# A change to a kernel

A Trainium2 kernel in raw Bass. Each change is traced through the code before it is run; then its result is given, and at the end why.

## The inputs

From the reference program:

~~~python
D_MODEL = 1024
BATCH = 1
SEQ = 256
DEPTH = 2
CHUNK = 64
SSM_WIDTH = D_MODEL // 4
SSM_GROUP = 16
SSM_GROUPS = SSM_WIDTH // SSM_GROUP
SSM_STATE = 64
GMLP_WIDTH = D_MODEL // 4
GMLP_HEADS = 4
GMLP_HEAD_DIM = GMLP_WIDTH // GMLP_HEADS
GMLP_WINDOW = 128
DIFF_WIDTH = D_MODEL // 2
DIFF_HEADS = 4
DIFF_VDIM = DIFF_WIDTH // DIFF_HEADS
DIFF_QK_DIM = DIFF_VDIM // 2
MIX_WIDTH = SSM_WIDTH + GMLP_WIDTH + DIFF_WIDTH
IN_COLS = SSM_WIDTH + 2 * GMLP_WIDTH + 3 * DIFF_WIDTH
D_FF = ((8 * D_MODEL // 3 + 127) // 128) * 128
CONV_WIDTH = 3
ROPE_THETA = 10000.0
Q_BLOCK = 128
EPS = 1e-6
DEPTH_2 = 1
HEAD_DIM = 64
BRANCH_WIDTH = D_MODEL // 2
A_GROUPS = ((128, 1), (512, 4), (2048, 16))
A_HEADS = BRANCH_WIDTH // HEAD_DIM
B_HEADS = BRANCH_WIDTH // HEAD_DIM
B_KV_HEADS = B_HEADS // 4
M_HEADS = 4
M_HEAD_DIM = BRANCH_WIDTH // M_HEADS
N_MEM = 256
GRID_W = 64
NORM_EPS = 1e-6
NEG_INF = -1e30
N_BRANCHES = 3
A_QKV = 3 * len(A_GROUPS) * A_HEADS * HEAD_DIM
def setup_inputs(seed=0):
    out = dict(first_inputs(seed))
    for name, value in second_inputs(seed + 1).items():
        if name != "x":
            out[name + "_2"] = value
    return out
def setup_inputs(seed=0):
    import zlib
    import numpy as np
    out = dict(_drawn_inputs(seed))
    spreads = {}
    factors = {'ssm_a_re': 64.0,
     'ssm_a_im': 22.256,
     'ssm_log_dt': 25.032,
     'ssm_b_re': 30.064,
     'ssm_b_im': 31.32,
     'ssm_c_re': 30.632,
     'ssm_c_im': 32.224,
     'ssm_b_glu': 46.296,
     'gmlp_v_g': 5.421,
     'gmlp_b_s': 4.666,
     'q_norm_g': 4.05,
     'k_norm_g': 4.53,
     'lambda_k1': 8.0,
     'subln_g': 3.681,
     'ffn_norm_g': 2.832,
     'b_merge_2': 14.395,
     'q_norm_2': 40.289,
     'k_norm_2': 58.074,
     'g_mem_2': 22.798,
     'conv_b': 2.998,
     'g_pre_2': 3.488,
     'w_br_a_2': 8.0,
     'g_post_2': 8.0}
    for name, (base, spread) in spreads.items():
        noise = np.random.default_rng([zlib.crc32(name.encode()), seed]).standard_normal(out[name].shape)
        drawn = base * np.exp(spread * noise) if base else spread * noise
        out[name] = __import__('jax').numpy.asarray(drawn.astype(out[name].dtype))
    for name, factor in factors.items():
        out[name] = (out[name] * factor).astype(out[name].dtype)
    return out
~~~

## The kernel

This version passes the check below. Parts that the changes do not touch are left out, as marked.

~~~python
from contextlib import ExitStack
import math
import numpy as np
import concourse.bass as bass
from concourse import mybir
P = 128
TOK, TT = 256, 2
D, KD = 1024, 8
LAYERS = 2
GROUPS, GCH, STATE = 16, 16, 64
ST = GROUPS * STATE // P
QKD, VD, DH = 64, 128, 4
# ... lines 13 to 20 left out
STEP, NC = 4, 64
# ... lines 22 to 80 left out
def buf(name):
    return BUF[chunk(name)]
# ... lines 83 to 88 left out
COL, NCOL = spans(("are", 16), ("aim", 16), ("ldt", 16), ("gattn", 16), ("gffn", 16), ("dskip", 4),
# ... lines 90 to 92 left out
CST, NCST = spans(("ident", 128), ("cos", 128), ("sin", 128), ("acos", 128), ("asin", 128),
                  ("mdiff", 384))
def build(nc, weights, x, mem, cols, rows, lams, bmerge, consts, amask, bexp, cexp, wst, wglu, out):
    with ExitStack() as ctx:
        def sbt(stack, name, shape, dt=F32):
            return stack.enter_context(nc.sbuf_tensor(name, shape, dt))
        sems = {}
        def sem(name):
            if name not in sems:
                sems[name] = ctx.enter_context(nc.semaphore(name))
            return sems[name]
# ... lines 104 to 116 left out
        cst = sbt(ctx, "cst", [P, NCST])
# ... lines 118 to 134 left out
        def col(name, i=0, n=None):
            a, b = COL[name]
            return colv[:, a + i:(a + i + n) if n else b]
        def row(name, i=0, n=None):
            a, b = ROW[name]
            return rowv[:, a + i:(a + i + n) if n else b]
        def cs(name):
            a, b = CST[name]
            return cst[:, a:b]
        ident = cs("ident")
        skip, ident4 = cs("mdiff")[:, 0:256], cs("mdiff")[:, 256:384]
        def wide(ap, n, dim=1):
            a = ap.unsqueeze(dim)
            shape = list(a.shape)
            shape[dim] = n
            return a.to_broadcast(shape)
# ... lines 151 to 158 left out
        gpw = sbt(one, "gpw", [P, 2, ST, STEP + 1, 32])
# ... lines 160 to 163 left out
        apw = sbt(one, "apw", [P, 2, STEP + 1, 16])
        ptmp = sbt(one, "ptmp", [P, 1024])
        bexr = ptmp[:, 0:512].rearrange("p (c f n) -> p c f n", c=2, f=2)
# ... lines 167 to 171 left out
        chunks = sbt(one, "chunks", [P, NC])
        mix = ExitStack()
        one.enter_context(mix)
        ropeq = sbt(mix, "ropeq", [P, 4, TT, QKD])
        uT = sbt(mix, "uT", [P, 2, STEP, NC])
# ... lines 177 to 180 left out
        kT = sbt(mix, "kT", [P, DH, TOK])
        v_sb = sbt(mix, "v_sb", [P, TT, 512])
        qh = sbt(mix, "qh", [P, 2, TT, 512])
        qn, hsq = qh[:, 0, :, :], qh[:, 1, :, :]
        ug = sbt(mix, "ug", [P, TT, 256])
# ... lines 186 to 191 stand in the diff
        ffs = ExitStack()
        one.enter_context(ffs)
        hth = sbt(ffs, "hth", [P, FT, TOK], F32R)
# ... lines 195 to 230 left out
        PJ = [ctx.enter_context(nc.psum_tensor(f"PJ{i}", [P, TT, 512], F32)) for i in range(2)]
# ... lines 232 to 254 left out
        MAGIC = 12582912.0
# ... lines 256 to 258 left out
        def phase_turns(dve, link, l):
            f, k = phase_scratch(l)
            by_state = f.rearrange("p (s c) -> p s c", s=ST)
            link(dve.tensor_tensor(by_state, wide(sp_[:, 19, 8 * l:8 * l + 8], NC, 2), wide(chunks[:, :], ST), ALU.mult))
            link(dve.tensor_scalar(k, f, MAGIC, None, ALU.add))
            dve.scalar_tensor_tensor(out=f, in0=k, scalar=-MAGIC, in1=f, op0=ALU.add, op1=ALU.subtract).then_inc(sem("turns_ready"), 1)
        def phase_tables(act, l):
# ... lines 266 to 273 left out
            act.activation(k, k, ACT.Square, scale=math.sqrt(2.0)).then_inc(sem("etab_ready"), 1)
            act.wait_ge(sem("etab_ready"), 4 * l + 3)
            act.activation(co, k, ACT.Identity, scale=-1.0, bias=1.0).then_inc(sem("etab_ready"), 1)
        def decay_table(eng, link, l):
            link(eng.memset(decay[:, :, 0:1], 0.0), False)
            link(eng.tensor_copy(decay[:, :, 1:NC], wide(sp_[:, 21, 8 * l:8 * l + 8], NC - 1, 2)))
        def fold_coefficient(eng, link, l, tmp):
            eng.wait_ge(sem("cex_landed"), 16 * (l + 1))
            cr, ci, nci, ncr = (wide(sp_[:, r, 8 * l:8 * l + 8], 32, 2) for r in (9, 10, 11, 12))
            re, im = cex[:, 0, :, :], cex[:, 1, :, :]
            t = tmp[:, 0:256].rearrange("p (s h) -> p s h", s=ST)
            for c, (i0, k0, i1, k1) in enumerate(((re, cr, im, nci), (re, nci, im, ncr))):
                o = gpw[:, c, :, 0, :]
                link(eng.tensor_tensor(o, i0, k0, ALU.mult), False)
                link(eng.tensor_tensor(t, i1, k1, ALU.mult))
                link(eng.tensor_tensor(o, o, t, ALU.add))
        def output_powers(eng, link, l, c, tmp):
            ar, ai = (wide(apw[:, c, 1:STEP + 1, 8 * l:8 * l + 8].rearrange("p t s -> p s t"), 32, 3) for c in range(2))
            cr, nci = (wide(gpw[:, c, :, 0, :], STEP, 2) for c in range(2))
            t = tmp.rearrange("p (s t h) -> p s t h", s=ST, t=STEP)
            i0, k0, i1, k1, op = ((cr, ar, nci, ai, ALU.add), (nci, ar, cr, ai, ALU.subtract))[c]
            o = gpw[:, c, :, 1:STEP + 1, :]
            link(eng.tensor_tensor(o, i0, k0, ALU.mult), False)
            link(eng.tensor_tensor(t, i1, k1, ALU.mult))
            link(eng.tensor_tensor(o, o, t, op))
        def input_powers(eng, link, l, c, x, tmp):
            ar, ai = (wide(apw[:, k, 1:STEP, 8 * l:8 * l + 8].rearrange("p t s -> p s t"), 32, 3) for k in range(2))
            br, bi = (wide(bex[:, k, :, :], STEP - 1, 2) for k in range(2))
            xv = x.rearrange("p (s t h) -> p s t h", s=ST, t=STEP)
            t = tmp[:, 0:ST * 96].rearrange("p (s t h) -> p s t h", s=ST, t=STEP - 1)
            o = xv[:, :, 1:STEP, :]
            i1, k1, op = (bi, ai, ALU.subtract) if c == 0 else (br, ai, ALU.add)
# ... lines 306 to 309 left out
            eng.sem_inc(sem("xpow_ready"), 1)
        @block.sync
# ... lines 312 to 318 stand in the diff
            for p, (nm, j) in enumerate(STREAM):
                if p >= LOADS:
                    sp.wait_ge(pair_used, p - LOADS + 1)
                sp.dma_start(raw[:, p % LOADS, :], weights[FIRST[chunk(nm)] + j]).then_inc(raw_landed[p % LOADS], 16)
                if p == 1:
# ... lines 324 to 330 stand in the diff
                if p == 6:
                    small(ug[:, :, :].rearrange("p t d -> p (t d)"), lams.to_broadcast([P, NLAM]), "lam_landed")
                    small(wsts[:], wst[0], "mixw_landed")
                if p == 8:
                    small(wglus[:], wglu[0], "mixw_landed")
                    small(colv[:, n_par:NCOL], cols[:, n_par:NCOL], "conv_landed")
                if p == FIRST[chunk("up0_0")] + 6:
                    for s in ("glu_done", "sgu_done"):
                        sp.wait_ge(sem(s), 1)
                    small(bexr, bexp[1], "bex_landed")
                    small(cex[:], cexp[1], "cex_landed")
                    small(wsts[:], wst[1], "mixw_landed")
                    small(wglus[:], wglu[1], "mixw_landed")
                if p == FIRST[chunk("up1_2")]:
                    sp.wait_ge(sem("xt_tr"), 8 * 4)
                    for t in range(TT):
                        small(xn[:, t, :], mem[t * P:(t + 1) * P, :], "mem_landed")
                if p == FIRST[chunk("gb")]:
                    sp.wait_ge(pair_used, end_pair("down1_1"))
                    for c in range(TT):
                        for t in range(TT):
                            small(mraw[64 * t:64 * t + 64, 256 * c:256 * c + 256], amask[c::2, TOK * t:TOK * t + TOK], "ma_landed")
                    for t in range(TT):
                        small(mraw[64 * t:64 * t + 64, 512:1024], amask[0::2, 512:1024], "ma_landed")
                if p == FIRST[chunk("up1_0")] + 6:
                    sp.wait_ge(sem("k_terms"), 2 * LAYERS)
                    a, b = CST["cos"][0], CST["asin"][1]
                    for c in range(TT):
                        for t in range(TT):
                            small(cst[64 * t:64 * t + 64, a:b].rearrange("p (k t d) -> p k t d", k=4, t=TT)[:, :, c, :],
                                  consts[c::2, a:b].rearrange("p (k t d) -> p k t d", k=4, t=TT)[:, :, t, :], "tables_landed")
                if p == FIRST[chunk("mg2")]:
                    sp.wait_ge(sem("bm_out"), BH + MH)
                    for c in range(TT):
                        for t in range(TT):
                            small(xpar[c][64 * t:64 * t + 64, :], xres[c::2, t, :], "xpar_landed")
                for i in range(6):
                    if p == (FIRST[chunk("mg1")] + 3 if i < 2 else FIRST[chunk(f"mg{i}")] + 2):
# ... lines 369 to 372 left out
                        small(brow[:, i % 2, :], bmerge[:, 512 * i:512 * i + 512].to_broadcast([P, 512]), f"brow_landed{i % 2}")
            sp.wait_ge(sem("apv_done"), AH * TT // 2)
            small(gpost[:], bmerge[:, 3 * D:4 * D].to_broadcast([P, D]), "gpost_landed")
# ... lines 376 to 404 left out
        def _(pe):
# ... lines 406 to 463 left out
            def project(name, fm=False, xh=xth, xl=xtl, ready=None, pairs=None, order=None, half=None):
                c = chunk(name)
                _, n_k, cw = CHUNKS[c]
                banks = [PJ[BUF[c]][:, 0, :], PJ[BUF[c]][:, 1, :]]
                per = 1024 // cw
                for j in (range(PAIRS[c]) if pairs is None else pairs):
                    if j == 0:
                        emptied(name)
                    if ready:
                        pe.wait_ge(ready[0], ready[1] + (j + 1) * ready[2])
                    m = pair_products(SLOT[name, j], (order[j] if order else j) * per, banks, fm, xh, xl, cw,
                                      j == 0, j == PAIRS[c] - 1, half)
                    m.then_inc(pair_used, 1)
# ... lines 477 to 479 left out
            def norm_transposes(n, tiles=(0, 1)):
                if tiles[0] == 0:
                    if n == 0:
                        pe.wait_ge(sem("ident_landed"), 16)
# ... lines 484 to 523 left out
            for l in range(LAYERS):
# ... lines 525 to 584 left out
                def scores(b):
# ... lines 586 to 595 left out
                    for i, h in enumerate(heads):
                        for c, bank in enumerate(DBANKS[b]):
                            m = pe.matmul(bank[:, i * n:(i + 1) * n], qT[c * QKD:(c + 1) * QKD, h, t * P:(t + 1) * P],
                                          kT[c * QKD:(c + 1) * QKD, h, 0:n], start=False, stop=True, skip_group_check=True)
                    m.then_inc(sem("da_sc"), 1)
                pt_bank = (B[:, 1, :], A[:, 0, :], S0[:, :])
                def prob_transposes(b):
# ... lines 603 to 609 left out
                    for i in range(4):
                        m = pe.transpose(pt_bank[b][:, i * P:(i + 1) * P], sm[:, b % 2, 1, i * P:(i + 1) * P], ident)
                    m.then_inc(sem("da_tr"), 1)
                def values(b):
# ... lines 614 to 618 left out
                    for i, h in enumerate(heads):
# ... lines 620 to 631 left out
                def sgu_transposes():
                    pe.wait_ge(sem("sgu_ready"), 4 * (l + 1))
                    for f in range(2):
                        for t in range(TT):
                            m = pe.transpose(B[:, 0, f * TOK + t * P:f * TOK + (t + 1) * P], xn[:, t, 512 + f * P:512 + (f + 1) * P], ident)
                    m.then_inc(sem("mix_tr"), 1)
                def diff_transposes():
                    pe.wait_ge(sem("diff_ready"), 8 * (l + 1))
                    pe.wait_ge(sem("da_pt"), 3 * (l + 1))
                    for f in range(4):
                        for t in range(TT):
                            m = pe.transpose((S1, S0)[f // 2][:, (f % 2) * TOK + t * P:(f % 2) * TOK + (t + 1) * P],
                                             xn[:, t, f * P:(f + 1) * P], ident)
# ... lines 645 to 647 left out
                    toeplitz_products(l, 0, B[:, 0, :])
                emptied(f"q{l}")
                if l == 0:
# ... lines 651 to 657 stand in the diff
                if l:
                    pe.wait_ge(sem("resid"), 8 * l)
                    toeplitz_products(l, 1, B[:, 1, :])
                tile_pairs(f"q{l}", 1, 0, range(4), xth, xtl, ready=32 * l)
                if l == 0:
                    pe.wait_ge(sem("bex_ready"), 1)
                    pe.wait_ge(sem("xt_lo"), 16)
                    for c in range(2):
                        project("k0", pairs=[2 * c])
                        input_transposes(0, c, AUX[2 * c:2 * c + 2])
                        project("k0", pairs=[2 * c + 1])
                else:
                    pe.wait_ge(sem("mt_ready"), 8 * (l + 1))
                    project(f"k{l}")
                project(f"ssm_u{l}", fm=True)
                pe.wait_ge(sem("bt_ready"), 4 * (l + 1))
# ... lines 674 to 681 stand in the diff
                    shuffle_in()
                    project(f"gmlp{l}", pairs=[1])
                    head_transposes(1, (S0, S1))
                    input_products()
                project(f"gmlp{l}", pairs=[2, 3])
                if l == 0:
                    pe.wait_ge(sem("maskb_ready"), 3)
                scores(0)
                if l == 0:
                    project("v0", pairs=[0, 1])
# ... lines 692 to 694 left out
                    project("v0", pairs=[2])
# ... lines 696 to 699 left out
                    project("v0", pairs=[3])
                else:
                    project(f"v{l}", pairs=[0])
                    scores(1)
                    project(f"v{l}", pairs=[1])
                    sgu_products()
                    project(f"v{l}", pairs=[2])
                    prob_transposes(0)
                    project(f"v{l}", pairs=[3])
# ... lines 709 to 716 left out
                project(f"out{l}_0", pairs=[0], **out_terms)
                prob_transposes(2)
                project(f"out{l}_1", pairs=[0], **out_terms)
                values(2)
                project(f"out{l}_0", pairs=[1], **out_terms)
                project(f"out{l}_1", pairs=[1], half=diff_transposes, **out_terms)
                project(f"out{l}_0", pairs=[2, 3], **out_terms)
                last_pairs(f"out{l}_1", 2, OUT_PAIRS, xth, xtl)
                norm_transposes(1 + 2 * l)
                keep_busy(PJ[buf(f"up{l}_0")][:, 0, :], 9)
                xt = (sem("xt_lo"), 16 * (1 + 2 * l), 4)
                for j in range(UNITS):
                    project(f"up{l}_{j}", fm=True, ready=xt)
# ... lines 730 to 734 left out
                project(f"down{l}_0", xh=hth, xl=htl, ready=(sem("ht_lo"), UNITS * l, 1))
# ... lines 736 to 740 left out
            project("km", fm=True, xh=memh, xl=meml, ready=(sem("xt_lo"), 64, 4))
            norm_transposes(5)
            project("vm", xh=memh, xl=meml)
            project("mq", fm=True, ready=(sem("xt_lo"), 80, 4))
# ... lines 745 to 869 left out
            for nm in BRANCH_ORDER:
# ... lines 871 to 874 left out
                for j in range(2):
                    project("br" + nm, xh=oth[:, 4 * b:4 * b + 4, :], xl=otl[:, 4 * b:4 * b + 4, :],
                            ready=(sem("o_lo"), 2 * b, 1), pairs=[j])
                    if nm == "b0" and j == 0:
                        a_values(AD - 1)
            project("wo0", ready=(sem("m_lo"), 0, 1), pairs=[0])
            for f in range(4, KD):
                merge_transposes(f)
            project("wo0", ready=(sem("m_lo"), 0, 1), pairs=[1, 2, 3])
            last_pairs("wo1", 0, range(4), xth, xtl)
        @block.scalar
        def _(act):
            at = [0]
            def hi_upto(n):
                while at[0] < min(n, NPAIRS):
                    p = at[0]
                    act.wait_ge(raw_landed[p % LOADS], 16 * (p // LOADS + 1))
                    if p >= HIGHS:
                        act.wait_ge(pair_used, p - HIGHS + 1)
                    act.activation(whi[:, p % HIGHS, :], raw[:, p % LOADS, :], ACT.Copy).then_inc(hi_ready, 1)
                    at[0] += 1
# ... lines 896 to 916 left out
            def b_evac(l, bank):
                act.wait_ge(sem("bex_tr"), l + 1)
                act.copy(bex[:, :, :, :], bank).then_inc(sem("bex_ready"), 1)
# ... lines 920 to 923 left out
            def toeplitz_evac(l, b, bank):
                act.wait_ge(sem("mt_done"), 2 * l + b + 1)
                for j in range(STEP):
                    rows_, at_ = slice(32 * j, 32 * j + 32), 32 * (STEP - 1 - j)
                    act.copy(mT[rows_, 4 * b:4 * b + 4, at_:P],
                             bank[rows_, :].rearrange("p (q n) -> p q n", q=4)[:, :, 0:P - at_]).then_inc(sem("mt_ready"), 1)
            act.wait_ge(sem("par_landed"), 16)
# ... lines 931 to 935 left out
            act.wait_ge(sem("par_ready"), 2)
# ... lines 937 to 939 left out
            norm_hi(0, 0)
            hi_upto(2)
# ... lines 942 to 956 stand in the diff
                def head_squares(which, src_):
                    act.wait_ge(pair_used, s0 + 4 * which + 4)
# ... lines 959 to 964 left out
                if l == 0:
                    hi_upto(10)
                    for c in range(2):
                        transposed_evac(0, c, AUX[2 * c:2 * c + 2])
                        act.copy(x_tile(c).rearrange("p (s t h) -> p s t h", s=ST, t=STEP), wide(bex[:, c, :, :], STEP, 2))\
# ... lines 970 to 975 left out
                act.copy(uT[:, :, :, :], A[:, 0, :].rearrange("p (f c j) -> p f j c", f=2, j=STEP)).then_inc(sem("u_ready"), 1)
                act.wait_ge(sem("qk_tr"), 2 * l + 1)
                act.copy(qT[:, 0:2, :], T0[:, :]).then_inc(sem("qk_ev"), 1)
                act.copy(qT[:, 2:4, :], T1[:, :]).then_inc(sem("qk_ev"), 1)
                if l:
# ... lines 981 to 989 stand in the diff
                hi_upto(s0 + 18)
                act.wait_ge(pair_used, s0 + 14)
# ... lines 992 to 997 left out
                def gate_inputs():
                    if l == 0:
                        act.wait_ge(sem("par_ready"), 5)
# ... lines 1001 to 1007 left out
                def exps(b, c):
# ... lines 1009 to 1015 left out
                    for i, h in enumerate(heads):
# ... lines 1017 to 1060 left out
                act.copy(md[:, 0, :, :].rearrange("p f (c j) -> p f j c", j=STEP),
                         B[:, 1, :].rearrange("p (f j c) -> p f j c", f=2, j=STEP)).then_inc(sem("g_ready"), 1)
# ... lines 1063 to 1146 left out
            for t in range(TT):
                act.copy(kmT[:, 2 * t:2 * t + 2, :], PJ[buf("km")][:, t, :]).then_inc(sem("mem_ev"), 1)
# ... lines 1149 to 1151 left out
            for t in range(TT):
                act.copy(vm[:, t, :], PJ[buf("vm")][:, t, :]).then_inc(sem("mem_ev"), 1)
            hi_upto(end_pair("mq") + 4)
            act.wait_ge(pair_used, end_pair("mq"))
            for t in range(TT):
                act.copy(mqT[:, 2 * t:2 * t + 2, :], PJ[buf("mq")][:, t, :]).then_inc(sem("mq_ev"), 1)
            hi_upto(end_pair("bq") + 4)
            act.wait_ge(pair_used, end_pair("bq"))
            for t in range(TT):
                act.activation(sm2[:, t, 0:512], PJ[buf("bq")][:, t, :], ACT.Square).then_inc(sem("bsq_ready"), 1)
            def gate_tanh(nm, th):
# ... lines 1163 to 1166 left out
                for t in range(TT):
                    act.activation(th[:, t, 0:512], PJ[buf(nm)][:, t, :], ACT.Tanh, scale=0.5).then_inc(sem("th_ready"), 1)
# ... lines 1169 to 1173 left out
            for t in range(TT):
                act.activation(pT2[:, t, 0, :], PJ[buf("bkv")][:, t, 0:P], ACT.Square).then_inc(sem("bsq_ready"), 1)
                act.copy(bv[:, t, :], PJ[buf("bkv")][:, t, P:2 * P]).then_inc(sem("bv_ready"), 1)
# ... lines 1177 to 1183 left out
            for c, nm in enumerate(A_CHUNKS):
                for j in range(4):
                    n = 4 * c + j
                    hi_upto(F2 + n + 3)
                    if j == 1 and c >= 7:
# ... lines 1189 to 1192 left out
                        for t in range(TT):
                            act.copy(va[:, g, t, :], PJ[buf(f"av{g}")][:, t, :]).then_inc(sem("av_ready"), 1)
# ... lines 1195 to 1226 left out
            for n in range(24):
# ... lines 1228 to 1235 left out
                if d is not None:
                    if d:
                        act.wait_ge(sem("apv_done"), d)
                    for half, bank in enumerate((T0, T1)):
# ... lines 1240 to 1255 left out
            for i in range(2):
                nm = f"wo{i}"
                hi_upto(end_pair(nm) + 4)
                for t in range(TT):
# ... lines 1260 to 1265 left out
                    act.activation(sqs[:, :], PJ[buf(nm)][:, t, :], ACT.Square,
                                   accum_out=ssq[:, 6, 2 * t + i:2 * t + i + 1]).then_inc(sem("ssq_ready"), 1)
        @block.gpsimd
        def _(pool):
# ... lines 1270 to 1272 left out
            def link(ins, wait=True):
                steps[0] += 1
                ins.then_inc(sem("pool_chain"), 1)
                if wait:
                    pool.wait_ge(sem("pool_chain"), steps[0])
# ... lines 1278 to 1299 stand in the diff
                    link(pool.tensor_copy(x_tile(c).rearrange("p (s t h) -> p s t h", s=ST, t=STEP), wide(bex[:, c, :, :], STEP, 2)))
                pool.sem_inc(sem("gpow_ready"), 1)
            def amplitude_powers():
                t1, t2 = (ptmp[:, 512 + 64 * i:576 + 64 * i].rearrange("p (c k s) -> p c k s", c=2, k=2) for i in range(2))
                for k in (1, 2):
                    known = apw[:, :, 1:k + 1, :]
                    ar, ai = (wide(wide(apw[:, c, k, :], k), 2) for c in range(2))
                    link(pool.tensor_tensor(t1[:, :, 0:k, :], known, ar, ALU.mult), False)
                    link(pool.tensor_tensor(t2[:, :, 0:k, :], known, ai, ALU.mult))
                    link(pool.tensor_tensor(apw[:, 0, k + 1:2 * k + 1, :], t1[:, 0, 0:k, :], t2[:, 1, 0:k, :], ALU.subtract), False)
                    link(pool.tensor_tensor(apw[:, 1, k + 1:2 * k + 1, :], t1[:, 1, 0:k, :], t2[:, 0, 0:k, :], ALU.add))
            def head_powers(l, which):
                pool.wait_ge(sem("hss_ready"), 2 * l + which + 1)
                if which:
                    power(hr[:, 1, 0:16], hsk[:, 1, :], 16, QKD, "hr_ready")
                else:
                    link(pool.tensor_scalar(hr[:, 0, 0:16], hsk[:, 0, :], 64.0 / QKD, 64.0 * EPS, ALU.mult, ALU.add))
                    pool.tensor_tensor(hr8[:, :], hr[:, 0, 0:16], mhalf[:, 0:16], ALU.pow).then_inc(sem("hr_ready"), 1)
            def gate_power(l):
# ... lines 1319 to 1342 stand in the diff
            for l in range(LAYERS):
                if l > 0:
                    norm_rstd(2)
                    head_powers(l, 0)
                    head_powers(l, 1)
# ... lines 1348 to 1357 left out
                norm_rstd(1 + 2 * l)
                for j in range(UNITS):
# ... lines 1360 to 1364 left out
                    if l + 1 == LAYERS and j == 6:
                        norm_rstd(4)
                    if l + 1 < LAYERS:
                        if j in (3, 4):
# ... lines 1369 to 1375 stand in the diff
                            replicate_inputs(l + 1)
                        if j == 10:
                            decay_table(pool, link, l + 1)
                            pool.sem_inc(sem("decay_ready"), 1)
            norm_rstd(5)
# ... lines 1381 to 1391 left out
            for c in range(6):
                if c == 0:
                    pool.wait_ge(sem("b_tr"), 1)
                for t in range(TT):
# ... lines 1396 to 1400 left out
                    pool.tensor_tensor(o8[:, :, 0:32], c8[:, :, 0:32], s8[:, :, 32:64], ALU.subtract).then_inc(sem("a_rope"), 1)
# ... lines 1402 to 1413 left out
            norm_rstd(6)
        @block.vector
        def _(dve):
            at = [0]
            steps = [0]
            def link(ins, wait=True):
                steps[0] += 1
                ins.then_inc(sem("dve_chain"), 1)
                if wait:
                    dve.wait_ge(sem("dve_chain"), steps[0])
            def lo_upto(n):
                while at[0] < min(n, NPAIRS):
                    p = at[0]
                    dve.wait_ge(hi_ready, p + 1)
                    dve.tensor_tensor(wlo[:, p % LOADS, :], raw[:, p % LOADS, :], whi[:, p % HIGHS, :].bitcast(F32),
                                      ALU.subtract).then_inc(lo_ready, 1)
                    at[0] += 1
# ... lines 1431 to 1435 left out
            def norm_lo(n, t=None, fs=range(KD)):
                g, o = NORM_GAIN[n]
                xh, xl = (memh, meml) if n == 4 else (xth, xtl)
                for f in fs:
                    if n in BY_TILE:
                        part = slice(t * P, t * P + P)
                        dve.wait_ge(sem("xt_hi"), 16 * n + 8 * t + (f // 4 * 4 + 4))
                        dve.scalar_tensor_tensor(out=xl[:, f, part], in0=norm_part(n, f, t), scalar=col(g, o + f, 1),
                                                 in1=xh[:, f, part].bitcast(F32), op0=ALU.mult, op1=ALU.subtract)\
                           .then_inc(sem("xt_lo"), 1)
                        continue
                    dve.wait_ge(sem("xt_hi"), 16 * n + f // 2 * 4 + 4)
                    dve.scalar_tensor_tensor(out=halves(xl[:, f, :]), in0=tokens(AUX[f // 2][:, (f % 2) * TOK:(f % 2 + 1) * TOK], n),
                                             scalar=col(g, o + f, 1), in1=halves(xh[:, f, :].bitcast(F32)),
                                             op0=ALU.mult, op1=ALU.subtract).then_inc(sem("xt_lo"), 2)
            v = [sp_[:, i, :] for i in range(24)]
            dve.wait_ge(sem("par_landed"), 16)
            for first, last in (("gattn", "gffn"), ("gpre", "gmem")):
                gains = colv[:, COL[first][0]:COL[last][1]]
                link(dve.tensor_scalar(gains, gains, math.sqrt(D), None, ALU.mult))
            dve.sem_inc(sem("par_ready"), 1)
# ... lines 1457 to 1459 left out
            link(dve.tensor_scalar(v[4], v[2], 1.0 / (2 * math.pi), None, ALU.mult))
# ... lines 1461 to 1463 left out
            c2 = round((2 * math.pi - c1) * 2 ** 21) / 2 ** 21
            c3 = 2 * math.pi - c1 - c2
            src_ = v[2]
            for cc in (c1, c2, c3):
                link(dve.scalar_tensor_tensor(out=v[5], in0=v[4], scalar=-cc, in1=src_, op0=ALU.mult, op1=ALU.add))
# ... lines 1469 to 1478 stand in the diff
            link(dve.tensor_tensor(apw[:, 0, 1, :], v[3], v[8], ALU.mult), False)
# ... lines 1480 to 1499 stand in the diff
                link(dve.tensor_tensor(v[16], are, are, ALU.mult))
                link(dve.tensor_tensor(v[17], aim, aim, ALU.mult))
                link(dve.tensor_tensor(v[16], v[16], v[17], ALU.add))
                link(dve.reciprocal(v[16], v[16]))
                link(dve.tensor_tensor(v[17], v[14], are, ALU.mult))
                link(dve.tensor_tensor(v[18], v[15], aim, ALU.mult))
                link(dve.tensor_tensor(v[17], v[17], v[18], ALU.add))
                link(dve.tensor_tensor(v[9], v[17], v[16], ALU.mult))
                link(dve.tensor_tensor(v[17], v[15], are, ALU.mult))
                link(dve.tensor_tensor(v[18], v[14], aim, ALU.mult))
                link(dve.tensor_tensor(v[17], v[17], v[18], ALU.subtract))
                link(dve.tensor_tensor(v[10], v[17], v[16], ALU.mult))
                link(dve.tensor_scalar(v[11], v[10], -1.0, None, ALU.mult))
                link(dve.tensor_scalar(v[12], v[9], -1.0, None, ALU.mult))
                dve.sem_inc(sem("par_ready"), 1)
            def lambdas():
# ... lines 1516 to 1518 left out
                for l in range(LAYERS):
                    for i, (a, b) in enumerate((("lq1", "lk1"), ("lq2", "lk2"))):
                        ra, rb = (lamrow[:, LAM[z][0] + 64 * l:LAM[z][0] + 64 * l + 64] for z in (a, b))
                        link(dve.tensor_tensor_reduce(sqs2[:, :], ra, rb, 1.0, 0.0,
                                                      ALU.mult, ALU.add, lamv[:, 4 * i + l:4 * i + l + 1]))
                dve.sem_inc(sem("par_ready"), 1)
# ... lines 1525 to 1532 stand in the diff
                def rotary(i, src_, terms, done, ahead):
                    co, si = heads8(qn[:, :, :]), heads8(sm[:, 0, :, :])
                    dve.tensor_tensor(co, heads8(src_[:, :, :]), wide(ropeq[:, 2 * i, :, :], 8, 2), ALU.mult).then_inc(sem(terms), 1)
                    dve.tensor_tensor(si, heads8(src_[:, :, :]), wide(ropeq[:, 2 * i + 1, :, :], 8, 2), ALU.mult).then_inc(sem(terms), 1)
# ... lines 1537 to 1539 left out
                    dve.tensor_tensor(o8[:, :, :, 0:32], co[:, :, :, 0:32], si[:, :, :, 32:64], ALU.subtract).then_inc(sem(done), 1)
# ... lines 1541 to 1546 left out
                def rotate(re, im, sign):
                    link(dve.tensor_tensor(sv[:, 0:2, :, :], wide(re, 2), etab[:, :, :, :], ALU.mult), False)
                    m = dve.tensor_tensor(sv[:, 2:4, :, :], wide(im, 2), etab[:, :, :, :], ALU.mult)
                    link(m)
                    plus, minus = (ALU.add, ALU.subtract) if sign < 0 else (ALU.subtract, ALU.add)
# ... lines 1552 to 1555 left out
                def batch_max(b):
# ... lines 1557 to 1559 left out
                    for c, bank in enumerate(DBANKS[b]):
# ... lines 1561 to 1581 left out
                def diff_norm(t):
                    dve.wait_ge(sem("or_ready"), 2 * l + t + 1)
                    for h in range(DH):
                        dve.scalar_tensor_tensor(out=xn[:, t, h * VD:(h + 1) * VD], in0=(T0, T1)[t][:, h * VD:(h + 1) * VD],
                                                 scalar=hr[:, 0, 4 * t + h:4 * t + h + 1], in1=row("sub", VD * l, VD),
                                                 op0=ALU.mult, op1=ALU.mult).then_inc(sem("diff_ready"), 1)
                def mix_low(first, bank, count):
                    dve.wait_ge(sem("mix_hi"), 4 * l + count)
                    dve.tensor_tensor(xtl[:, first:first + 2, :], bank.rearrange("p (f d) -> p f d", f=2),
                                      xth[:, first:first + 2, :].bitcast(F32), ALU.subtract).then_inc(sem("mix_lo"), 1)
# ... lines 1592 to 1600 stand in the diff
                    dve.memset(wsts[64:128, :, 0:64], 0.0).then_inc(sem("wst_ready"), 1)
                    lo_upto(s0 + 13)
# ... lines 1603 to 1609 stand in the diff
                dve.tensor_tensor(k8, k8, wide(hr[:, 1, :].rearrange("p (t g) -> p t g", t=TT), QKD, 3), ALU.mult)\
                   .then_inc(sem("k_scaled"), 1)
                if l == 0:
# ... lines 1613 to 1626 left out
                def gate_rows():
# ... lines 1628 to 1630 left out
                    for t in range(TT):
                        dve.scalar_tensor_tensor(out=xn[:, t, 768:1024], in0=B[:, t, 256:512], scalar=gr[:, l, t:t + 1],
                                                 in1=row("vg", 256 * l, 256), op0=ALU.mult, op1=ALU.mult).then_inc(sem("vn_ready"), 1)
# ... lines 1634 to 1647 left out
                else:
# ... lines 1649 to 1656 left out
                    for k in range(LAYERS):
                        link(dve.tensor_tensor(nlam[:, k:k + 1], lamv[:, 6 + k:7 + k], lamv[:, 2 + k:3 + k], ALU.subtract))
# ... lines 1659 to 1665 left out
                    for k in range(LAYERS):
                        link(dve.tensor_scalar(row("sub", VD * k, VD), row("sub", VD * k, VD), math.sqrt(VD) * (1.0 - LAMBDA_INIT[k]),
# ... lines 1668 to 1691 left out
                dve.wait_ge(sem("mix_hi"), 4 * l + 2)
                dve.scalar_tensor_tensor(out=xtl[:, 0:2, :], in0=md[:, 2, :, :], scalar=0.5, in1=xth[:, 0:2, :].bitcast(F32),
                                         op0=ALU.mult, op1=ALU.subtract).then_inc(sem("mix_lo"), 1)
# ... lines 1695 to 1701 stand in the diff
                    c = chunk(nm)
                    n = (2 if l + 1 < LAYERS else 5) if nm[0] == "d" else 2 * l + 1
                    lo_upto(ahead)
                    for t in range(TT):
# ... lines 1706 to 1709 left out
                        dve.tensor_tensor(xres[:, t, 512 * i:512 * i + 512], PJ[BUF[c]][:, t, :],
                                          xres[:, t, 512 * i:512 * i + 512], ALU.add).then_inc(sem("resid"), 1)
                        if i == 1:
                            if n == 2 and t == 1:
                                norm_lo(2, 0, range(4, KD))
                            norm_scale(n, xres, t)
                            if n == 2 and t == 0:
                                lo_upto(ahead + 2)
                                norm_lo(2, 0, range(4))
                residual(f"out{l}_0", 0, s0 + 27)
                residual(f"out{l}_1", 1, s0 + 27)
                norm_lo(1 + 2 * l)
                if l == 0:
                    dve.wait_ge(sem("conv_landed"), 16)
                def unit_taps(j):
                    c = chunk(f"up{l}_{j}")
                    n0 = 4 * (UNITS * l + j)
                    for tap, sh in ((1, 1), (0, 2)):
                        for i in range(4):
# ... lines 1729 to 1733 left out
                            dve.scalar_tensor_tensor(
                                out=acc[:, j % 2, i, sh:TOK],
                                in0=PJ[BUF[c]][:, i // 2, (i % 2) * TOK:(i % 2 + 1) * TOK - sh],
                                scalar=colv[:, k + tap:k + tap + 1], in1=acc[:, j % 2, i, sh:TOK],
                                op0=ALU.mult, op1=ALU.add).then_inc(sem("conv_m" if tap == 1 else "conv_d"), 1)
                def unit_lo(j):
                    dve.wait_ge(sem("ht_hi"), UNITS * l + j + 1)
                    dve.tensor_tensor(htl[:, 2 * j:2 * j + 2, :], gtd[:, j % 2, :, :], hth[:, 2 * j:2 * j + 2, :].bitcast(F32),
                                      ALU.subtract).then_inc(sem("ht_lo"), 1)
                for j in range(UNITS + 1):
# ... lines 1744 to 1749 left out
                    if l + 1 < LAYERS and j == 9:
                        dve.wait_ge(sem("gpow_ready"), 4)
                        phase_turns(dve, link, 1)
# ... lines 1753 to 1768 left out
            for i, (g, tb) in enumerate((("qn2", aco), ("qn2", asi), ("kn2", aco), ("kn2", asi))):
                if i == 0:
                    dve.wait_ge(sem("tables_landed"), 16 * 4)
                dve.tensor_tensor(tabq[:, i, :, :], tb, wide(row(g), TT), ALU.mult).then_inc(sem("tabq_ready"), 1)
            lo_upto(end_pair("bq") + 3)
            def head_norm_rope(heads, squares_, source, sq_sem, n_sq, which, temp, outs, sems_, lo_ahead):
# ... lines 1775 to 1785 left out
                for t in range(TT):
                    g8 = source(t).rearrange("p (g d) -> p g d", g=heads)
                    x8 = temp(t, 0).rearrange("p (g d) -> p g d", g=heads)
                    dve.tensor_tensor(x8, g8, wide(hr[:, which, heads * t:heads * t + heads], HD, 2), ALU.mult).then_inc(sem(sems_[0]), 1)
                dve.wait_ge(sem(sems_[0]), 2)
                for t in range(TT):
# ... lines 1792 to 1797 left out
                    for o in outs(t, x16, t16):
                        o16, xx, tt_ = o
                        dve.tensor_tensor(o16[:, :, 0:16], xx[:, :, 0:16], tt_[:, :, 16:32], ALU.subtract).then_inc(sem(sems_[1]), 1)
# ... lines 1801 to 1827 left out
            def rot_terms(c, tiles):
# ... lines 1829 to 1834 left out
                for t in tiles:
                    g8 = PJ[buf(nm)][:, t, :].rearrange("p (g d) -> p g d", g=8)
                    for i, tb in enumerate((cosv, sinv)):
                        o8 = xn[:, t, i * 512:(i + 1) * 512].rearrange("p (g d) -> p g d", g=8)
                        dve.tensor_tensor(o8, g8, wide(tb[:, t, :], 8), ALU.mult).then_inc(sem("rot_terms"), 1)
# ... lines 1840 to 1877 left out
            def output_lo(i):
                dve.wait_ge(sem("o_hi"), i + 1)
                dve.scalar_tensor_tensor(out=otl[:, 2 * i:2 * i + 2, :], in0=gatf[:, i // 2, i % 2 * 2:i % 2 * 2 + 2, :],
                                         scalar=0.5, in1=oth[:, 2 * i:2 * i + 2, :].bitcast(F32),
                                         op0=ALU.mult, op1=ALU.subtract).then_inc(sem("o_lo"), 1)
# ... lines 1883 to 1919 left out
            def merged_lo(i):
                dve.wait_ge(sem("m_hi"), i + 1)
                dve.scalar_tensor_tensor(out=xtl[:, 2 * i:2 * i + 2, :], in0=AUX[i][:, :].rearrange("p (f n) -> p f n", f=2),
                                         scalar=0.5, in1=xth[:, 2 * i:2 * i + 2, :].bitcast(F32),
                                         op0=ALU.mult, op1=ALU.subtract).then_inc(sem("m_lo"), 1)
# ... lines 1925 to 1968 left out
    return COL["conv"][0] + (l * 2 * FT + tile) * 4
# ... lines 1970 to 1991 left out
def layout(i):
    def cut(w, n):
        return w.reshape(w.shape[0] // P, P, w.shape[1])
    tiles = {}
# ... lines 1996 to 2012 left out
        tiles[nm] = w[:, at:at + n]
# ... lines 2014 to 2020 left out
    for (nm, k, n), first, pairs in zip(CHUNKS, FIRST, PAIRS):
# ... lines 2022 to 2037 left out
    conv = np.concatenate([i["conv_w"], i["conv_b"][:, None, :]], axis=1)
# ... lines 2039 to 2069 left out
~~~

## The check

Each version is built for the chip and then run in the instruction-level simulator with its race detector on. The run must end, and the outputs must be finite and agree with the reference within bounds. A version can fail by a data race, a semaphore race, a deadlock, NaN or inf, wrong values, a read of memory that it has not written, or a refusal by the build. The simulator fills memory that was never written with NaN and refuses most reads of bytes that still belong to an earlier tile. The race detector takes semaphore waits and drains, with what follows from them, as order. Queue order serves between TensorE's matmuls and transposes, except in the row-tile case below; on another engine it does not order a compute instruction's write after an earlier compute instruction's read, whatever the distance. It also counts as data races, when nothing orders them, two engines on one PSUM bank and 32-partition quadrant, reads included; two matmuls from different row tiles of one tiling mode into one bank and quadrant; and two Pool instructions in which different Q7 cores both read or both write the same 16 partitions, the cores being counted from each operand's start partition. A wait on an engine's compute instruction covers its earlier compute instructions. Most reads of SBUF or PSUM bytes last written under another tensor's name are refused, padding included.

## Change 1, to the kernel above

~~~diff
--- before.py
+++ after.py
@@ -186,6 +186,7 @@
         sm = sbt(mix, "sm", [P, 2, 2, 512])
         pT = sbt(mix, "pT", [P, 2, 4, P])
         st_ = sbt(mix, "st_", [P, 3, 8, 4])
+        mdiff = kT[:, 0:2, :].rearrange("p f n -> p (f n)")[:, 0:384]
         sv = qh[:, :, :, :].rearrange("p a b (s c) -> p (a b s) c", c=NC).rearrange("p (k s) c -> p k s c", k=4)
         gs = uT[:, :, :, :].rearrange("p f j c -> p (f j) c")
         mix.close()
@@ -312,7 +313,7 @@
         def _(sp):
             def small(dst, src, s):
                 sp.dma_start(dst, src).then_inc(sem(s), 16)
-            n_par, n_id = COL["conv"][0], CST["ident"][1]
+            n_par, n_id, n_mask = COL["conv"][0], CST["ident"][1], CST["mdiff"][0]
             small(colv[:, 0:n_par], cols[:, 0:n_par], "par_landed")
             small(xres[:, 0, :], x[0:P, :], "x_landed0")
             small(cst[:, 0:n_id], consts[:, 0:n_id], "ident_landed")
@@ -324,7 +325,8 @@
                     small(xres[:, 1, :], x[P:2 * P, :], "x_landed1")
                     small(bexr, bexp[0], "bex_landed")
                 if p == 4:
-                    small(cst[:, n_id:NCST], consts[:, n_id:NCST], "cst_landed")
+                    small(cst[:, n_id:n_mask], consts[:, n_id:n_mask], "cst_landed")
+                    small(mdiff[:], consts[:, n_mask:NCST], "cst_landed")
                     small(rowv[:], rows.to_broadcast([P, NROW]), "cst_landed")
                 if p == 5:
                     small(cex[:], cexp[0], "cex_landed")
@@ -651,7 +653,7 @@
                     norm_transposes(0, (0,))
                 for j in range(4):
                     tile_pairs(f"q{l}", 0, j, range(4), xth, xtl, ready=32 * l, upto=j + 1)
-                    if l == 0 and j == 1:
+                    if l == 0 and j == 0:
                         b_transposes(0, B[:, 0, :])
                     if j == 2:
                         norm_transposes(2 * l, (1,))
@@ -674,8 +676,9 @@
                 head_transposes(0, (T0, T1))
                 if l == 0:
                     shuffle_in()
+                    project("gmlp0", pairs=[0])
                     input_products()
-                    project("gmlp0", pairs=[0, 1])
+                    project("gmlp0", pairs=[1])
                     head_transposes(1, (S0, S1))
                 else:
                     project(f"gmlp{l}", pairs=[0])
@@ -942,15 +945,15 @@
             act.wait_ge(sem("x_landed1"), 16)
             for half in range(2):
                 squares(0, xres, 1, half)
+            b_evac(0, PJ[buf("k0")][:, 0, :])
             hi_upto(4)
-            b_evac(0, PJ[buf("k0")][:, 0, :])
             norm_hi(0, 1)
             hi_upto(6)
-            act.wait_ge(sem("cst_landed"), 32)
+            act.wait_ge(sem("cst_landed"), 48)
             act.copy(identb[:, :], ident).then_inc(sem("maskb_ready"), 1)
             for t, k in ((0, 4), (1, 2)):
                 act.copy(maskb[:, t, :].rearrange("p (h n) -> p h n", h=k),
-                         wide(cs("mdiff")[:, 0:128] if t == 0 else cs("mdiff")[:, 128:384], k)).then_inc(sem("maskb_ready"), 1)
+                         wide(mdiff[:, 0:128] if t == 0 else mdiff[:, 128:384], k)).then_inc(sem("maskb_ready"), 1)
             for l in range(LAYERS):
                 A, B = PJ[buf(f"q{l}")], PJ[buf(f"k{l}")]
                 s0 = slot(f"q{l}")
@@ -981,9 +984,10 @@
                     hi_upto(s0 + 16)
                 act.wait_ge(sem("uc_done"), l + 1)
                 act.copy(uc[:, :, :], A[:, 1, :]).then_inc(sem("uc_ready"), 1)
-                hi_upto(s0 + 17)
+                hi_upto(s0 + 16)
                 if l == 0:
                     phase_tables(act, 0)
+                hi_upto(s0 + 17)
                 act.wait_ge(sem("qk_tr"), 2 * l + 2)
                 act.copy(kT[:, 0:2, :], S0[:, :]).then_inc(sem("qk_ev"), 1)
                 act.copy(kT[:, 2:4, :], S1[:, :]).then_inc(sem("qk_ev"), 1)
@@ -1278,22 +1282,19 @@
             def power(out_, in_, n, width, signal):
                 link(pool.tensor_scalar(out_, in_, 1.0 / width, EPS, ALU.mult, ALU.add))
                 pool.tensor_tensor(out_, out_, mhalf[:, 0:n], ALU.pow).then_inc(sem(signal), 1)
-            def norm_rstd(n):
+            def norm_rstd(n, tiles=range(TT)):
                 if n not in AT_ONCE:
                     pool.wait_ge(sem("ssq_ready"), 4 * n + 2)
                     link(pool.tensor_scalar(ssm1[:, n, :], ssq[:, n, 0:4:2], D * EPS, None, ALU.add))
-                for t in range(TT):
+                for t in tiles:
                     pool.wait_ge(sem("ssq_ready"), 4 * n + (2 * t + 2 if n in AT_ONCE else 3 + t))
                     if n in AT_ONCE:
                         link(pool.tensor_scalar(ssm1[:, n, t:t + 1], ssq[:, n, 2 * t:2 * t + 1], D * EPS, None, ALU.add))
                     link(pool.tensor_tensor(rstd[:, n, t:t + 1], ssq[:, n, 2 * t + 1:2 * t + 2], ssm1[:, n, t:t + 1], ALU.add))
                     pool.tensor_tensor(rstd[:, n, t:t + 1], rstd[:, n, t:t + 1], mhalf[:, 0:1], ALU.pow).then_inc(sem("rstd_ready"), 1)
-            def folded(l):
+            def skip_rows(l):
                 for f in range(2):
                     link(pool.tensor_scalar(skip[:, f * P:(f + 1) * P], ident, col("dskip", 2 * l + f, 1), None, ALU.mult))
-                if l == 0:
-                    pool.wait_ge(sem("par_ready"), 4)
-                fold_coefficient(pool, link, l, ptmp)
             def replicate_inputs(l):
                 pool.wait_ge(sem("bt_done"), 2 * (l + 1))
                 for c in range(2):
@@ -1319,24 +1320,26 @@
                 pool.wait_ge(sem("gss_ready"), 2 * (l + 1))
                 power(gr[:, l, :], gss[:, l, :], 2, 256, "gr_ready")
             link(pool.memset(mT[:], 0.0))
-            norm_rstd(0)
+            norm_rstd(0, (0,))
+            link(pool.tensor_tensor(skip[:, 0:64], ident[:, 0:64], ident[:, 64:128], ALU.add))
+            link(pool.tensor_tensor(skip[:, 0:32], skip[:, 0:32], skip[:, 32:64], ALU.add))
+            link(pool.tensor_copy(ident4.rearrange("p (t h) -> p t h", t=STEP), wide(skip[:, 0:32], STEP)))
+            skip_rows(0)
             pool.wait_ge(sem("par_ready"), 3)
             amplitude_powers()
+            norm_rstd(0, (1,))
             pool.wait_ge(sem("bex_ready"), 1)
             input_powers(pool, link, 0, 0, x_tile(0), ptmp)
             input_powers(pool, link, 0, 1, x_tile(1), ptmp)
-            head_powers(0, 0)
             link(pool.tensor_tensor(sp_[:, 20, :], sp_[:, 3, :], sp_[:, 3, :], ALU.mult))
             link(pool.tensor_tensor(sp_[:, 21, :], sp_[:, 20, :], sp_[:, 20, :], ALU.mult))
             decay_table(pool, link, 0)
             pool.sem_inc(sem("decay_ready"), 1)
-            pool.wait_ge(sem("maskb_ready"), 3)
-            link(pool.tensor_tensor(skip[:, 0:64], ident[:, 0:64], ident[:, 64:128], ALU.add))
-            link(pool.tensor_tensor(skip[:, 0:32], skip[:, 0:32], skip[:, 32:64], ALU.add))
-            link(pool.tensor_copy(ident4.rearrange("p (t h) -> p t h", t=STEP), wide(skip[:, 0:32], STEP)))
-            folded(0)
+            pool.wait_ge(sem("par_ready"), 4)
+            fold_coefficient(pool, link, 0, ptmp)
+            output_powers(pool, link, 0, 0, ptmp)
+            head_powers(0, 0)
             head_powers(0, 1)
-            output_powers(pool, link, 0, 0, ptmp)
             output_powers(pool, link, 0, 1, ptmp)
             pool.sem_inc(sem("gpow_ready"), 1)
             gate_power(0)
@@ -1369,7 +1372,8 @@
                             pool.wait_ge(sem("bex_ready"), l + 2)
                             input_powers(pool, link, l + 1, j - 3, x_tile(j - 3), ptmp)
                         if j == 5:
-                            folded(l + 1)
+                            skip_rows(l + 1)
+                            fold_coefficient(pool, link, l + 1, ptmp)
                         if j in (6, 7):
                             output_powers(pool, link, l + 1, j - 6, ptmp)
                         if j == 8:
@@ -1469,10 +1473,15 @@
                 src_ = v[5]
             link(dve.tensor_scalar(v[5], v[5], 3.1415925, -3.1415925, ALU.min, ALU.max))
             dve.sem_inc(sem("par_ready"), 1)
+            link(dve.tensor_scalar(v[19], v[5], 2.0 / math.pi, None, ALU.mult))
+            link(dve.tensor_scalar(v[18], v[19], MAGIC, None, ALU.add))
+            link(dve.tensor_scalar(v[18], v[18], -MAGIC, None, ALU.add))
+            link(dve.tensor_tensor(v[19], v[19], v[18], ALU.subtract))
+            link(dve.memset(chunks[:, :], 1.0))
+            link(dve.tensor_tensor_scan(chunks[:, :], chunks[:, :], chunks[:, :], -1.0, ALU.mult, ALU.add))
+            phase_turns(dve, link, 0)
             norm_scale(0, xres, 0)
             lo_upto(1)
-            norm_lo(0, 0)
-            lo_upto(2)
             dve.wait_ge(sem("par_a"), 4)
             link(dve.tensor_tensor(v[13], v[7], v[7], ALU.mult))
             link(dve.tensor_scalar(v[8], v[13], -2.0, 1.0, ALU.mult, ALU.add))
@@ -1480,20 +1489,19 @@
             link(dve.tensor_tensor(apw[:, 1, 1, :], v[3], v[6], ALU.mult))
             dve.sem_inc(sem("par_ready"), 1)
             v[15] = apw[:, 1, 1, :]
+            norm_lo(0, 0)
             lo_upto(3)
             norm_scale(0, xres, 1)
             lo_upto(4)
-            link(dve.tensor_scalar(v[19], v[5], 2.0 / math.pi, None, ALU.mult))
-            link(dve.tensor_scalar(v[18], v[19], MAGIC, None, ALU.add))
-            link(dve.tensor_scalar(v[18], v[18], -MAGIC, None, ALU.add))
-            link(dve.tensor_tensor(v[19], v[19], v[18], ALU.subtract))
-            link(dve.memset(chunks[:, :], 1.0))
-            link(dve.tensor_tensor_scan(chunks[:, :], chunks[:, :], chunks[:, :], -1.0, ALU.mult, ALU.add))
-            norm_lo(0, 1)
-            lo_upto(7)
-            dve.wait_ge(sem("cst_landed"), 32)
+            dve.wait_ge(sem("cst_landed"), 48)
             cosv = cs("cos").rearrange("p (t d) -> p t d", t=TT)
             sinv = cs("sin").rearrange("p (t d) -> p t d", t=TT)
+            def rotation_rows(l):
+                for i, (g, tb_) in enumerate((("qg", cosv), ("qg", sinv), ("kg", cosv), ("kg", sinv))):
+                    link(dve.tensor_tensor(ropeq[:, i, :, :], tb_, wide(row(g, 64 * l, 64), TT), ALU.mult))
+            rotation_rows(0)
+            norm_lo(0, 1)
+            lo_upto(6)
             def coefficients():
                 are, aim = col("are"), col("aim")
                 link(dve.tensor_scalar(v[14], apw[:, 0, 1, :], -1.0, None, ALU.add))
@@ -1525,8 +1533,10 @@
             for l in range(LAYERS):
                 A, B = PJ[buf(f"q{l}")], PJ[buf(f"k{l}")]
                 s0 = slot(f"q{l}")
-                for i, (g, tb_) in enumerate((("qg", cosv), ("qg", sinv), ("kg", cosv), ("kg", sinv))):
-                    link(dve.tensor_tensor(ropeq[:, i, :, :], tb_, wide(row(g, 64 * l, 64), TT), ALU.mult))
+                if l:
+                    rotation_rows(l)
+                else:
+                    coefficients()
                 lo_upto(s0 + (9 if l else 7))
                 def heads8(ap):
                     return ap.rearrange("p t (g d) -> p t g d", g=8)
@@ -1592,9 +1602,6 @@
                 head_sums(0)
                 lo_upto(s0 + 8)
                 rotary(0, A, "q_terms", "q_rot", s0 + (10 if l else 9))
-                if l == 0:
-                    lo_upto(s0 + 10)
-                    coefficients()
                 lo_upto(s0 + 11)
                 if l:
                     dve.wait_ge(sem("mixw_landed"), 32 * (l + 1))
@@ -1603,7 +1610,6 @@
                 head_sums(1)
                 rotary(1, B, "k_terms", "k_rot", s0 + (14 if l else 12))
                 if l == 0:
-                    phase_turns(dve, link, 0)
                     lo_upto(s0 + 13)
                 dve.wait_ge(sem("hr_ready"), 2 * l + 2)
                 k8 = heads8(xn[:, :, 512:1024])
@@ -1695,7 +1701,7 @@
                 lo_upto(s0 + 23)
                 diff_sums(1)
                 diff_norm(1)
-                lo_upto(s0 + 26)
+                lo_upto(s0 + (26 if l else 24))
                 mix_low(4, S1[:, :], 3)
                 mix_low(6, S0[:, :], 4)
                 def residual(nm, i, ahead):
~~~

### Trace

1. Hunks in order.
- `mdiff` becomes a view of `kT[:, 0:2, :]`, 384 of its 512 columns.
- SP adds `n_mask`; the `cst` load stops at `n_mask`, a third DMA fills `mdiff`, and `cst_landed` now totals 48.
- PE: `b_transposes(0, B[:, 0, :])` moves from j=1 to j=0; `gmlp0` pair 0 (slot 10) moves ahead of `input_products()`.
- ACT: `b_evac` moves before `hi_upto(4)`; the `cst_landed` wait becomes 48; the masks are read from `mdiff`; `phase_tables(act, 0)` sits between `hi_upto(s0 + 16)` and `hi_upto(s0 + 17)`.
- Pool: `norm_rstd` gains tiles; `folded` splits into `skip_rows` and `fold_coefficient`; the `skip` and `ident4` writes move to just after `norm_rstd(0, (0,))`; the `maskb_ready` wait is removed.
- DVE: the `v[19]`, `chunks` and `phase_turns` work moves early; `norm_lo(0, 0)` follows the third `par_ready`; the `cst_landed` wait and `rotation_rows(0)` precede `norm_lo(0, 1)`; `coefficients()` moves to the loop head; `lo_upto` bounds shrink.

2. `mdiff` bytes. The DMA writes them as `kT`, and ACT reads them as `kT` after `cst_landed` 48 (3 × 16), so name and data agree. ACT later writes `kT[:, 0:2, :]` after `qk_tr` 2. Is that write ordered after the ACT mask reads? Later ACT instructions increment `hi_ready`, DVE waits on it for the lows, PE consumes those pairs, and ACT waits on `pair_used` and `qk_tr`. A wait on a later ACT instruction covers the mask copies, so the write is ordered.

3. The `cst` mask columns. SP loads only `n_id:n_mask`, and the later `tables_landed` loads cover `cos` to `asin`. No DMA writes `skip` or `ident4` any more, so dropping `maskb_ready` is harmless for the destination columns. The source operand is a separate matter, taken in step 6.

4. The early `cst_landed` wait on DVE. Could SP be stuck before p=4? SP waits at `p >= LOADS` for `pair_used` of p-LOADS+1. In layer 0 tile 0 of q0 walks four pairs before tile 1, which needs `norm_lo(0, 1)`, now behind the `cst_landed` wait. With LOADS=4, p=4 needs `pair_used` 1 and a cycle would form; with LOADS of 5 or more, p=4 needs nothing. LOADS is left out. ACT waits separately with `if p >= HIGHS`, a wait that adds order only when HIGHS is below LOADS, and q0's four resident pairs ask for HIGHS of at least 4. That points to LOADS of 5 or more, but it is not proved. No deadlock is claimed.

5. The start-up chain. PE j=0 needs low 0 and `norm_lo(0, 0)`. DVE reaches these after `par_a`, which the printed order puts at no point behind `b_evac`. Then `bex_tr` 1 lets ACT run `b_evac` and `hi_upto(4)`, and DVE's `lo_upto(3)` follows. Pool waits for `par_ready` 3, which DVE signals before `lo_upto(3)`, then does `norm_rstd(0, (1,))`, which feeds `norm_scale(0, xres, 1)`. No cycle shows here.

6. The Pool identity read. The new sequence is
`link(pool.memset(mT[:], 0.0))`, `norm_rstd(0, (0,))`, `link(pool.tensor_tensor(skip[:, 0:64], ident[:, 0:64], ident[:, 64:128], ALU.add))`.
`ident` is `cst[:, 0:128]`, written by `small(cst[:, 0:n_id], consts[:, 0:n_id], "ident_landed")`. Which wait covers this DMA on Pool?
- `norm_rstd(0, (0,))` waits for `ssq_ready` at 2 (4·0+2·0+2, or 4·0+2 and then 3 if 0 is not in `AT_ONCE`).
- Those increments come from ACT squares of `xres`. Their inputs are `x_landed0`, and `x_landed1` for the other tile. The ACT start shown waits for `par_landed` 16 and `par_ready` 2.
- The printed wait on `ident_landed` is PE's, inside `norm_transposes` for n=0. Tile 0's transposes need `norm_scale(0, xres, 0)`, which needs the `rstd_ready` that this very Pool call gives, so they lie downstream, and PE's wait passes nothing back to Pool before this read.
- Before the change Pool first waited for `maskb_ready` 3. ACT gave that after `norm_hi(0, ...)`, hence after PE's transposes and PE's `ident_landed` wait. The removed line carried that order.

7. Could the parameter or x DMA order it instead? All three are issued by SP in the order par, x, ident. The Trainium skill's DMA page says DMAs on one queue do not complete in order and that only the full semaphore count shows that a DMA's data has landed. Here ident is even the last issued, so `par_landed` or `x_landed0` says nothing about it. The write of `cst[:, 0:128]` and the Pool read are unordered on the printed lines. The same holds for `skip_rows(0)`, which reads `ident` next; its `col("dskip")` is covered by `par_landed` through ACT. Lines 1270 to 1272 and 931 to 935 are left out; the earlier code had no need of an identity wait there.

8. `phase_turns` early. It writes `phase_scratch(0)`, left out, and ACT reads it much later. Whether that scratch is touched between, or overlaps `kT`, is undecided by printed lines. Its inputs are in order: `v[19]` and `chunks` are linked just before. `v[18]` is reused by `coefficients()` only after linked reads.

9. `par_ready` counts. The increments stay gains 1, `v[5]` 2, `apw` 3, coefficients 4, lambdas 5. Pool waits for 4 before `fold_coefficient`, and DVE gives it at the loop head without needing Pool's `head_powers`. The count closes.

10. `gmlp0` pair 0 before `input_products()`. It needs high 10. `hi_upto(10)` covers slots 0 to 9; lines 970 to 975 are left out and may go further, so this stays open. The low side is served by `lo_upto(s0 + 11)` before `head_sums(1)`.

11. Weighing. The identity read on Pool is unordered with its DMA on every schedule, and it occurs within the first few instructions. A simulator timing in which ident has already landed leaves the values right, yet the race detector still has no semaphore path. The possible stalls of steps 4 and 10 rest on unseen constants and lines and rank below. The forecast is a data race on `cst[:, 0:128]`, between SP's identity load and Pool's first `skip` instruction.

Verdict before the run: it fails with a data race (chance of passing: 22 in 100).

### Result

The version failed with a data race.

~~~text
RaceCondition: Single-core race (core 0)
READ(cst) without proper synchronization with prior op WRITE(cst) that updates ident_landed to 16, but this READ only waited on ident_landed >= 0. The prior op is SDMA packets on HWDGE queue of SP (qSPDynamicHW) engines 0,1,2,3,4,5,6,7,8,9,10,11,12,13,14,15 (#2 on engine 0).
Prior Instruction I-54 :  SP DMACopy out=[dt.float32@cst_set:[[1024, 128], [1, 128]]] in=[dt.float32@consts_in_set:[[1024, 128], [1, 128]]] queue=qSPDynamicHW mode=Copy oob_is_err=True cce_op=AluOpType.bypass single_packet=False ant_dge_precooked=True  update:S[ident_landed]+=16
Current Instruction I-9330 :  PL TensorTensor out=[dt.float32@cst_set+640:[[1024, 128], [1, 64]]] in=[dt.float32@cst_set:[[1024, 128], [1, 64]], dt.float32@cst_set+64:[[1024, 128], [1, 64]]] op=AluOpType.add  update:S[pool_chain]++1
~~~

## Why change 1 failed

Another version passed the same check. Against the failing version:

~~~diff
--- before.py
+++ after.py
@@ -1321,9 +1321,11 @@
                 power(gr[:, l, :], gss[:, l, :], 2, 256, "gr_ready")
             link(pool.memset(mT[:], 0.0))
             norm_rstd(0, (0,))
+            pool.wait_ge(sem("ident_landed"), 16)
             link(pool.tensor_tensor(skip[:, 0:64], ident[:, 0:64], ident[:, 64:128], ALU.add))
             link(pool.tensor_tensor(skip[:, 0:32], skip[:, 0:32], skip[:, 32:64], ALU.add))
             link(pool.tensor_copy(ident4.rearrange("p (t h) -> p t h", t=STEP), wide(skip[:, 0:32], STEP)))
+            pool.wait_ge(sem("par_landed"), 16)
             skip_rows(0)
             pool.wait_ge(sem("par_ready"), 3)
             amplitude_powers()
~~~

Pool's first `skip` instruction, `link(pool.tensor_tensor(skip[:, 0:64], ident[:, 0:64], ident[:, 64:128], ALU.add))`, reads `cst[:, 0:128]`. SP's load `small(cst[:, 0:n_id], consts[:, 0:n_id], "ident_landed")` writes those bytes. The message names exactly this pair, I-54 and I-9330, and says that the read had waited only for `ident_landed` >= 0.

In the passing kernel these lines stood behind `pool.wait_ge(sem("maskb_ready"), 3)`. ACT gives that count after `norm_hi(0, ...)`, so most likely after PE's transposes and PE's own `ident_landed` wait (the body of `norm_hi` is left out). The change moved the block to just after `norm_rstd(0, (0,))` and dropped the wait. The `ssq_ready` wait left in front of it rests on x data, and PE's tile 0 transposes come only after the `rstd_ready` that Pool gives in that call.

The rule comes from the message and the DMA page: the DMA's own full count shows that its data has landed, and queue order alone, or the count of a DMA issued before it, does not. The added `pool.wait_ge(sem("ident_landed"), 16)` is a real cure. The added `par_landed` wait guards `col("dskip")` in `skip_rows(0)`, which the message does not name.

By that page a chip could read stale identity bytes and build wrong `skip` and `ident4` tables (not run).

The trace in hindsight. Steps 6 and 7 decided it: the removed `maskb_ready` wait had carried the order, and the `par_landed` and `x_landed0` counts say nothing about the identity load. The message confirms the pair. Step 4 ended on a guess about LOADS, and its hint from HIGHS is weak. Steps 8 and 10 rested on left-out lines, as did step 5 on where `par_a` is given. The passing version keeps all of that code, so those doubts raise nothing under this check. Step 7's statement that `col("dskip")` is covered "through ACT" rests on ACT squares in left-out lines. The repair adds a direct `par_landed` wait, and no run shows whether it was needed.

To carry over. When a block moves ahead of a wait on its engine, trace every source operand, not only the destination, back to the DMA that loads it. Find a wait that carries that DMA's own full count, since a count from a DMA issued before it on the same queue does not.
